# A change to a kernel

A Trainium2 kernel in Tile for eight cores. Each change is traced through the code before it is run; then its result is given, and at the end why.

## The inputs

From the reference program:

~~~python
D_MODEL = 1024
BATCH = 1
SEQ = 512
DEPTH = 1
CHUNK = 64
N_META = 16
LEAD_PAD = CHUNK - N_META
A_HEADS = 16
A_KV_HEADS = 4
A_GROUP = A_HEADS // A_KV_HEADS
A_HEAD_DIM = 64
WINDOW = 128
WINDOW_CHUNKS = WINDOW // CHUNK
G_HEADS = 8
G_DK = 128
G_DV = 128
CONV_K = 4
FFN_HIDDEN = -(-8 * D_MODEL // (3 * 256)) * 256
ALPHA = (2 * DEPTH) ** 0.25
BETA_INIT = (8 * DEPTH) ** -0.25
A_Q = A_HEADS * A_HEAD_DIM
A_KV = A_KV_HEADS * A_HEAD_DIM
G_QK = G_HEADS * G_DK
G_VW = G_HEADS * G_DV
SPLITS = (A_Q, A_KV, A_KV, G_QK, G_QK, G_VW, G_VW, G_HEADS, G_HEADS, D_MODEL, D_MODEL)
SPLIT_IDX = [int(i) for i in np.cumsum(SPLITS)[:-1]]
PROJ_WIDTH = int(sum(SPLITS))
CONV_CH = 2 * G_QK + G_VW
kernel_name = "hybrid_swa_sink_gdn_gated_merge_deepnorm"
_drawn_inputs = setup_float32
def setup_float32(seed: int = 0) -> dict:
    key = jax.random.key(0)
    ks = jax.random.split(key, 24)
    f32 = jnp.float32
    def nrm(k, shape, scale):
        return jax.random.normal(k, shape, f32) * scale
    dt = jnp.exp(jax.random.uniform(ks[9], (DEPTH, G_HEADS), f32, math.log(1e-3), math.log(1e-1)))
    return {
        'x': nrm(ks[0], (BATCH, SEQ, D_MODEL), 1.0),
        'meta': nrm(ks[1], (N_META, D_MODEL), 1.0),
        'ln_in_g': 1.0 + nrm(ks[2], (D_MODEL,), 0.02),
        'ln_in_b': nrm(ks[3], (D_MODEL,), 0.02),
        'w_in': nrm(ks[4], (DEPTH, D_MODEL, PROJ_WIDTH), D_MODEL ** -0.5),
        'b_in': nrm(ks[5], (DEPTH, PROJ_WIDTH), 0.02),
        'attn_sinks': nrm(ks[6], (DEPTH, A_HEADS), 1.0),
        'conv_w': nrm(ks[7], (DEPTH, CONV_K, CONV_CH), CONV_K ** -0.5),
        'a_log': jnp.log(jax.random.uniform(ks[8], (DEPTH, G_HEADS), f32, 1.0, 16.0)),
        'dt_bias': dt + jnp.log(-jnp.expm1(-dt)),
        'gdn_norm_g': 1.0 + nrm(ks[10], (DEPTH, G_DV), 0.02),
        'w_branch_a': nrm(ks[11], (DEPTH, A_Q, D_MODEL), BETA_INIT * A_Q ** -0.5),
        'w_branch_b': nrm(ks[12], (DEPTH, G_VW, D_MODEL), BETA_INIT * G_VW ** -0.5),
        'w_out': nrm(ks[13], (DEPTH, D_MODEL, D_MODEL), BETA_INIT * D_MODEL ** -0.5),
        'b_out': nrm(ks[14], (DEPTH, D_MODEL), 0.02),
        'ln1_g': 1.0 + nrm(ks[15], (DEPTH, D_MODEL), 0.02),
        'ln1_b': nrm(ks[16], (DEPTH, D_MODEL), 0.02),
        'w_ffn_in': nrm(ks[17], (DEPTH, D_MODEL, 2 * FFN_HIDDEN), D_MODEL ** -0.5),
        'w_ffn_out': nrm(ks[18], (DEPTH, FFN_HIDDEN, D_MODEL), BETA_INIT * FFN_HIDDEN ** -0.5),
        'ln2_g': 1.0 + nrm(ks[19], (DEPTH, D_MODEL), 0.02),
        'ln2_b': nrm(ks[20], (DEPTH, D_MODEL), 0.02),
    }
def setup_float32(seed=0):
    import zlib
    import numpy as np
    out = dict(_drawn_inputs(seed))
    spreads = {}
    factors = {'meta': 4.492,
     'ln_in_b': 2.799,
     'b_in': 8.0,
     'attn_sinks': 200.0,
     'gdn_norm_g': 27.684,
     'b_out': 3.285,
     'ln1_g': 2.746,
     'ln1_b': 2.758,
     'ln2_g': 22.744,
     'ln2_b': 23.696,
     'w_branch_a': 5.884}
    for name, (base, spread) in spreads.items():
        noise = np.random.default_rng([zlib.crc32(name.encode()), seed]).standard_normal(out[name].shape)
        drawn = base * np.exp(spread * noise) if base else spread * noise
        out[name] = __import__('jax').numpy.asarray(drawn.astype(out[name].dtype))
    for name, factor in factors.items():
        out[name] = (out[name] * factor).astype(out[name].dtype)
    return out
def setup_inputs():
    return {k: jnp.asarray(v).astype(jnp.bfloat16) for k, v in setup_float32(0).items()}
~~~

## The kernel

This version passes the check below. Parts that the changes do not touch are left out, as marked.

~~~python
from concourse import mybir
import concourse.bass as bass
BF = mybir.dt.bfloat16
F32 = mybir.dt.float32
AF = mybir.ActivationFunctionType
ALU = mybir.AluOpType
AX = mybir.AxisListType
GROUPS = [list(range(8))]
ALL = ("core_a", "core_b", "hbm")
ALPHA = 2.0 ** 0.25
NEG = -1.0e30
TAGS = {"w_k": ("w2k", 7), "w_v": ("w2k", 7), "w_q": ("w2k", 7), "w_aq": ("w2k", 7), "w_ga": ("w2k", 7), "w_gb": ("w2k", 7), "w_z": ("w2k", 7),
        "Y": ("Y", 4), "TT": ("TT", 4), "Tn": ("Tn", 2), "sg": ("sg", 2),
        "kTth": ("th", 2), "vTth": ("th", 2), "qTth": ("th", 2),
        "wakd": ("a2k", 3), "Qb": ("a2k", 3), "Pe": ("a2k", 3), "Pn": ("a2k", 3), "PT": ("a2k", 3),
        "tg": ("f2k", 2), "xc": ("f2k", 2), "y": ("f2k", 2),
        "w_branch_a": ("w16k", 1), "part": ("w16k", 1), "htk": ("x4k", 1), "act": ("x4k", 1)}
def input_shard_spec():
    return {"w_ffn_out": (None, ALL, None), "x": (None, ALL, None), "meta": (ALL, None), "attn_sinks": (None, ALL),
            "dt_bias": (None, ALL), "a_log": (None, ALL)}
class Timed:
    LAT = {"PE": 0.2, "ACT": 0.15, "DVE": 0.15, "POOL": 0.15}
    def __init__(self, eng, name, clk, cur):
        self.eng, self.name, self.clk, self.cur = eng, name, clk, cur
    def cost(self, op, a, k):
# ... lines 26 to 30 left out
        n = 1
        for d_ in aps[0].shape[1:]:
            n *= d_
        psum = any("PSUM" in str(x.space).upper() for x in aps)
        if self.name == "PE":
            return max(0.036, 0.00053 * n)
        if self.name == "ACT":
            cols = sum(hasattr(k.get(x), "free_size") for x in ("bias", "scale"))
            return 0.085 + 0.00072 * n + 0.093 * cols + (0.075 if "accum_out" in k else 0.0)
        if self.name == "DVE":
            if op == "tensor_reduce":
                n = 432
            return 0.065 + (0.00104 if psum else 0.00055) * n
        if ALU.pow in a:
            return 0.35 + 0.158 * n
        return 0.14 + 0.0019 * n
    def __getattr__(self, op):
        f = getattr(self.eng, op)
        def call(*a, **k):
            r = f(*a, **k)
            start = max(self.clk[self.name], self.cur["ready"])
            self.clk[self.name] = start + self.cost(op, a, k)
            self.cur["fin"] = max(self.cur["fin"], self.clk[self.name] + self.LAT[self.name])
            return r
        return call
def kernel(tc, ins, outs):
    nc = tc.nc
    pid = nc.partition_id()
    with tc.sbuf_pool(name="sb", bufs=1) as sb, tc.psum_pool(name="ps", bufs=8) as psm, tc.manual_schedule():
        build(tc, nc, pid, ins, outs[0], sb, psm)
def build(tc, nc, pid, ins, out, sb, psm):
# ... lines 62 to 64 left out
    V, S, G, PE, LD = Timed(nc.vector, "DVE", clk, cur), Timed(nc.scalar, "ACT", clk, cur), Timed(nc.gpsimd, "POOL", clk, cur), Timed(nc.tensor, "PE", clk, cur), nc.sync
    uid = [0]
    def T(shape, dt=BF, name="t"):
        uid[0] += 1
        if name in TAGS:
            tag, n_ = TAGS[name]
            return sb.tile(shape, dt, name=f"{name}_{uid[0]}", tag=tag, bufs=n_)
        return sb.tile(shape, dt, name=f"{name}_{uid[0]}")
    def P(dt=F32, name="p"):
        uid[0] += 1
        return psm.tile([128, 512 if dt == F32 else 1024], dt, name=f"{name}_{uid[0]}", tag="bank")
    def mm(o, l, r, start=True, stop=True, **kw):
        return PE.matmul(o, l, r, start=start, stop=stop, **kw)
    def after(inst, on):
        tc.add_manual_dep(inst.ins, on.ins.name, mybir.DependencyInfo(mybir.DependencyClass.Sync, mybir.DependencyReason.DATA), reason="hold")
    cps = lambda o_, i_: S.copy(o_, i_)
    cpv = lambda o_, i_: V.tensor_copy(o_, i_)
    hA, hB = T([128, 8, 264], name="hA"), T([128, 8, 264], name="hB")
    rya, rgt, ybr = T([128, 8, 64], name="rya"), T([128, 8, 128], name="rgt"), T([128, 8, 64], name="ybr")
    h1T = [T([128, 8, 256], name="h1T") for _ in range(2)]
    prc = [h[:].rearrange("p r f -> p (r f)")[:, 0:2048].rearrange("p (i c) -> p i c", i=2) for h in (hA, hB)]
    fin = h1T
    hAf = hA[:].rearrange("p r f -> p (r f)")
    hA2 = [hAf[:, i * 1056:(i + 1) * 1056].rearrange("p (r f) -> p r f", r=8) for i in range(2)]
    dsts = {"hA0": hA2[0], "hA1": hA2[1], "hB": hB[:], "rya": rya[:], "rgt": rgt[:], "ybr": ybr[:]}
    flat = [h[:].rearrange("p r f -> p (r f)") for h in h1T]
    for e_ in range(2):
        dsts[f"h10{e_}"] = flat[0][:, e_ * 1024:(e_ + 1) * 1024].rearrange("p (r f) -> p r f", r=8)
    dsts["h11"] = h1T[1][:]
    for i in range(2):
        dsts[f"pr0{i}"] = prc[0][:, i]
    dsts["fi0"] = fin[0][:]
    dsts["pr10"] = prc[1][:, 0]
    for hf in range(2):
        dsts[f"pr11{hf}"] = prc[1][:, 1, hf * 512:(hf + 1) * 512]
    for i in range(2):
        dsts[f"fi1{i}"] = fin[1][i * 64:(i + 1) * 64]
    with tc.collective(replica_groups=GROUPS, shared_outs=list(dsts.values()), sems=len(dsts)) as cc:
        sem = dict(zip(dsts, cc.sems))
        def send(key, src, **pat):
            inc = cc.remote_dma_broadcast_einops(dsts[key], src, remote_sem=sem[key], **pat)
            cc.wait_inc(sem[key], inc, acquire=[dsts[key]])
        xa = T([66, 1024], name="xa")
        rl = T([16, 128], name="rl")
# ... lines 109 to 112 left out
        V.memset(wz[:], 0.0)
        onesb = T([128, 128], BF, "onesb")
        V.memset(onesb[:], 1.0)
        kv = pid // 2
        LD.dma_start(out=xa[0:64, :], in_=ins["x"][0, :, :])
        S.preload_act_table_set("abs_reciprocal_sqrt_and_small")
        S.dma_start(out=xa[64:66, :], in_=ins["meta"][:, :])
        S.dma_start(out=rl[0:8, :], in_=ins["ln_in_g"].rearrange("(k p) -> k p", p=128))
        S.dma_start(out=rl[8:16, :], in_=ins["ln_in_b"].rearrange("(k p) -> k p", p=128))
        S.dma_start(out=r1[:, 66:67], in_=ins["dt_bias"][:, :])
        S.dma_start(out=r1[:, 67:68], in_=ins["a_log"][:, :])
        ident = T([128, 128], BF, "ident")
        G.affine_select(ident[:], onesb[:], pattern=[[-1, 128]], compare_op=ALU.is_equal, fill=0.0, base=0, channel_multiplier=1)
        G.dma_start(out=ra[0:4, :], in_=b_in[0, 1536:1536 + 4096].rearrange("(k c) -> k c", c=1024)[:, bass.ds(pid * 128, 128)])
        G.dma_start(out=ra[4:16, :], in_=ins["conv_w"][0].rearrange("j (k c) -> j k c", c=1024)[:, :, bass.ds(pid * 128, 128)])
        G.dma_start(out=r1[:, 0:64], in_=b_in[0:1, bass.ds(kv * 64 + 1280, 64)])
        with nc.allow_non_contiguous_dma(reason="single values"):
            G.dma_start(out=r1[:, 64:66].unsqueeze(2), in_=b_in[0:1, 5632:5648].rearrange("o (a c) -> o a c", c=8)[:, :, bass.ds(pid, 1)])
        def wsrc(off, width):
            return w_in[0, :, bass.ds(off, width)].rearrange("(k p) c -> p k c", p=128)
        def wload(col0, name):
            t_ = T([128, 8, 128], name=name)
            return t_, LD.dma_start(out=t_[:], in_=wsrc(pid * 128 + col0, 128))
        wv2 = T([128, 8, 66], name="wv2")
        LD.dma_start(out=wv2[:, :, 0:64], in_=wsrc(kv * 64 + 1280, 64))
        for i_ in range(2):
            with nc.allow_non_contiguous_dma(reason="two columns"):
                LD.dma_start(out=wv2[:, :, 64 + i_:65 + i_], in_=wsrc(pid + 5632 + 8 * i_, 1))
            if i_ == 0:
                w_k, _ = wload(2560, "w_k")
        epsa = T([128, 1], F32, "epsa")
        V.memset(epsa[:], 1e-5 / ALPHA ** 2)
        eps5 = T([128, 1], F32, "eps5")
        V.memset(eps5[:], 1e-5)
        mhalf = T([128, 16], F32, "mhalf")
        V.memset(mhalf[:], -0.5)
        mhalf2, mtmp = T([128, 16], F32, "mhalf2"), T([128, 16], F32, "mtmp")
        V.memset(mhalf2[:], 2.0)
# ... lines 151 to 155 left out
        for n_ in "kvq":
# ... lines 157 to 159 left out
        def spin(n, w=512):
            for _ in range(n):
                mm(warm[:, 0:w], wz[:, 0:128], wz[:, 0:w])
# ... lines 163 to 166 left out
        st = T([66, 2, 6], F32, "st")
        for hf in range(2):
            V.bn_stats(st[:, hf, :], xa[:, hf * 512:(hf + 1) * 512])
        mv = T([66, 2], F32, "mv")
        V.bn_aggr(mv[:], st[:])
        lv = T([66, 2], F32, "lv")
        S.activation(lv[:, 1:2], mv[:, 1:2], AF.Abs_reciprocal_sqrt, bias=eps5[0:66, :])
        cl = T([128, 16], F32, "cl")
        V.tensor_copy(cl[:], pl[:, 0:16])
# ... lines 176 to 178 left out
        for k0, k1 in ((0, 2), (2, 4), (4, 8)):
            hf = k0 // 4
            V.tensor_scalar(xn[hf][:, k0 * 128 - hf * 512:k1 * 128 - hf * 512], xa[:, k0 * 128:k1 * 128], mv[:, 0:1], lv[:, 1:2], ALU.subtract, ALU.mult)
            for k in range(k0, k1):
                PE.transpose(px[2 * hf + k % 2][:, k % 4 // 2 * 66:(k % 4 // 2 + 1) * 66], xn[hf][:, k % 4 * 128:(k % 4 + 1) * 128], ident[0:66, 0:66])
            spin(2 if k1 < 8 else 8, 128)
        for k in range(8):
            hf = k // 4
            d_, s_ = hs[hf][:, k % 4, :], px[2 * hf + k % 2][:, k % 4 // 2 * 66:(k % 4 // 2 + 1) * 66]
            if k % 2:
                last_hs = S.activation(d_, s_, AF.Identity, bias=cl[:, 8 + k:9 + k], scale=cl[:, k:k + 1])
            else:
                V.tensor_scalar(d_, s_, cl[:, k:k + 1], cl[:, 8 + k:9 + k], ALU.mult, ALU.add)
        S.preload_act_table_set("natural_log_exp_and_others")
        for i in range(2):
            send(f"hA{i}", hs[0][:, 2 * i:2 * i + 2, :].rearrange("p k t -> p (k t)"), repeat="R p f -> S p R f")
        send("hB", hs[1][:].rearrange("p k t -> p (k t)"), repeat="R p f -> S p R f")
        hv = [h.rearrange("p r (k t) -> p k r t", t=66) for h in (hA2[0], hA2[1], hB[:])]
        def H(k):
            return hv[min(k // 2, 2)][:, k - 2 * min(k // 2, 2)]
        def hall(k):
            return H(k)[:, :, 0:64]
        def hmeta(k):
            return H(k)[:, :, 64:66]
        def htok(k, r_):
            return H(k)[:, r_, 0:64]
        hmr = T([128, 8, 128], name="hmr")
        def hmr_copy(kh):
            k0, n_ = ((0, 2), (2, 2), (4, 4))[kh]
            V.tensor_copy(hmr[:, k0:k0 + n_, :].rearrange("p k (c r m) -> p k c r m", c=8, m=2),
                          hv[kh][:, :, :, 64:66].unsqueeze(2).to_broadcast([128, n_, 8, 8, 2]))
# ... lines 210 to 229 left out
        U = T([128, 128], BF, "U")
        G.affine_select(U[:], onesb[:], pattern=[[1, 128]], compare_op=ALU.is_ge, fill=0.0, base=0, channel_multiplier=-1)
        SL = T([128, 128], BF, "SL")
# ... lines 233 to 235 left out
        def blockdiag(b, name):
            t_ = T([128, 128], BF, name)
            n = 128 // b
            G.affine_select(t_[:].rearrange("p (a b) -> p a b", b=b), onesb[:].rearrange("p (a b) -> p a b", b=b),
                            pattern=[[-b, n], [0, b]], compare_op=ALU.is_ge, fill=0.0, base=0, channel_multiplier=1)
            G.affine_select(t_[:].rearrange("p (a b) -> p a b", b=b), t_[:].rearrange("p (a b) -> p a b", b=b),
                            pattern=[[b, n], [0, b]], compare_op=ALU.is_ge, fill=0.0, base=b - 1, channel_multiplier=-1)
            return t_
# ... lines 244 to 248 left out
        w_q, _ = wload(1536, "w_q")
        w_aq, _ = wload(0, "w_aq")
# ... lines 251 to 259 left out
        w_ga, _ = wload(5648, "w_ga")
        w_gb, _ = wload(6672, "w_gb")
        w_z, _ = wload(4608, "w_z")
# ... lines 263 to 265 left out
        def wfull(name):
            t_ = T([128, 8, 1024], name=name)
            for k in range(0, 8, 2):
                pieces.append(LD.dma_start(out=t_[:, k:k + 2, :], in_=ins[name][0, k * 128:(k + 2) * 128, :].rearrange("(k p) c -> p k c", p=128)))
            return t_
# ... lines 271 to 284 left out
        gb2 = [T([128, 2, 256], name="gb2") for _ in range(2)]
        rows_ = []
        for i_, n_ in enumerate(("g", "b")):
# ... lines 288 to 292 left out
        def half(k, s):
            return H(k)[:, 4 * s:4 * s + 4, :]
        pk2 = [P(name="pk") for _ in range(2)]
        def proj_k_part(s, ks):
            for k in ks:
                mm(pk2[s][:, 0:264], w_k[:, k, :], half(k, s), start=(k == 0), stop=(k == 7))
# ... lines 299 to 315 left out
        for e_ in clk:
            clk[e_] = 0.0
        free = [0.0] * 5
        KEEP = {"m": 0, "f": 1, "d": 2}
        PEN = {0: 0.0, 1: 0.05, 2: 0.1, 3: 0.1, 4: 0.1}
        due = {}
        def spawn(gen, prio, indep=False):
            th_ = dict(gen=gen, prio=prio, indep=indep, ready=cur["fin"], name=gen.__name__)
            r_ = next(gen)
            th_["eng"], th_["cond"] = (r_, None) if isinstance(r_, str) else r_
            threads.append(th_)
        def put(k_, v_=True):
            sh[k_] = v_
            cur["puts"].append(k_)
        def rel(b_, n=1):
            cur["rels"] += [b_] * n
        def B(b_, name, dt=F32):
            free.sort()
            free.pop(0)
            return P(dt, name)
        def got(*keys, bank=None, n=1):
            def cond():
                if any(k_ not in sh_t for k_ in keys):
                    return None
                c_ = max([sh_t[k_] for k_ in keys] + [0.0])
                if bank is not None:
                    if len(free) < n + KEEP[bank]:
                        return None
                    c_ = max(c_, sorted(free)[n - 1])
                return c_
            return cond
        def run():
            while threads:
# ... lines 349 to 377 left out
                else:
                    th_["eng"], th_["cond"] = (r_, None) if isinstance(r_, str) else r_
        def on_act():
            return max(clk["ACT"], cur["ready"]) <= max(clk["DVE"], cur["ready"])
        def cpa(o_, i_):
            (cps if on_act() else cpv)(o_, i_)
        def bc4(c_):
            return c_.unsqueeze(2).to_broadcast([128, 4, 128])
        def r4(p_):
            return p_[:, 0:512].rearrange("p (t c) -> p t c", t=4)
        def tl(a, t):
            return a[:, 16 + t * 128:16 + (t + 1) * 128]
        def evac_half(n_, s, ps, bcol, on_act):
            src = ps[:, 0:264].rearrange("p (r t) -> p r t", t=66)
            d_ = bufs[n_][:, 19 + 256 * s:19 + 256 * (s + 1)].rearrange("p (r t) -> p r t", t=64)
            m_ = bufs[n_][:, 3 + 8 * s:11 + 8 * s].rearrange("p (r t) -> p r t", t=2)
            if on_act:
                S.activation(d_, src[:, :, 0:64], AF.Identity, bias=bcol)
                S.activation(m_, src[:, :, 64:66], AF.Identity, bias=bcol)
            else:
                V.tensor_scalar(d_, src[:, :, 0:64], bcol, None, ALU.add)
                V.tensor_scalar(m_, src[:, :, 64:66], bcol, None, ALU.add)
        def proj_k():
            for s in range(2):
                yield "PE"
                put(f"k{s}", pk2[s])
        def conv_silu(n_, jc, out_, b_, prio):
            th = T([128, 528], name=out_ + "th")
            o_ = T([128, 528], name=out_)
            fin_ = cur["fin"]
            for s in range(2):
                spawn(conv_half(n_, jc, out_, b_, s, th, o_), prio)
                threads[-1]["ready"] = fin_
            sh[out_ + "_"] = o_
            yield "DVE", got(out_ + "0", out_ + "1")
            put(out_, o_)
        def conv_half(n_, jc, out_, b_, s, th, o_):
            c_ = slice(264 * s, 264 * s + 264)
            yield "PE", got(bank=b_)
            p_ = B("f", "pc")
            for j in range(4):
                mm(p_[:, 0:264], dg[:, j * 3 + jc, :], bufs[n_][:, 264 * s + j:264 * s + j + 264], start=(j == 0), stop=(j == 3))
            yield "ACT", got("tbl")
            S.activation(th[:, c_], p_[:, 0:264], AF.Tanh, scale=0.5)
            yield "DVE"
            V.scalar_tensor_tensor(o_[:, c_], th[:, c_], 1.0, p_[:, 0:264], ALU.add, ALU.mult)
            rel("f")
            put(f"{out_}{s}")
        def gbcast(mask, p_):
            for t in range(4):
                sl = slice(t * 128, (t + 1) * 128)
                for i in range(2):
                    mm(p_[:, sl], lah[:, i, t:t + 1].to_broadcast([128, 128]), U[:], start=(i == 0), stop=False)
                mm(p_[:, sl], ident[:], mask[:], start=False)
# ... lines 432 to 495 left out
        def decay_T():
            yield "PE", got("Dm1", bank="f")
            pET = B("f", "pET", BF)
            for t in range(4):
                PE.transpose(pET[:, t * 128:(t + 1) * 128], Dm[:, t, :], ident[:])
            yield "DVE"
            V.tensor_tensor(DmT[:], r4(pET), ident[:].unsqueeze(1).to_broadcast([128, 4, 128]), ALU.add)
            rel("f")
            put("DmT")
# ... lines 505 to 519 left out
        def keys_k():
# ... lines 521 to 553 left out
            NM = T([16, 1, 16], name="NM")
# ... lines 555 to 560 left out
        def k_norm(ve):
            yield "POOL"
            r = T([128, 5], F32, "r")
            G.tensor_tensor(r[:], ve[:], mhalf[:, 0:5], ALU.pow)
            put("r")
            yield "DVE"
            V.scalar_tensor_tensor(cV, beta, 0.5, r[:], ALU.mult, ALU.mult)
            put("cV")
        VK = T([128, 4, 256], name="VK")
# ... lines 570 to 606 left out
        AT = T([128, 4, 128], name="AT")
# ... lines 608 to 640 left out
        wakd = T([128, 8, 128], name="wakd")
# ... lines 642 to 654 left out
        def dense_full(names, who="dense_full"):
            for n_, w, t_ in names:
                due[who] = t_
                yield "PE", got("wakd" if n_ == "ak" else "cb", bank="d")
                p_ = B("d", "p" + n_)
                for k in range(8):
                    if k:
                        due[who] = t_ + k * 0.5
                        yield "PE"
                    mm(p_[:], w[:, k, :], hall(k), start=(k == 0), stop=(k == 7))
                put(n_, p_)
# ... lines 666 to 669 left out
        Qb = T([128, 8, 2, 64], name="Qb")
        sya = T([128, 8, 64], name="sya")
        sgt = T([128, 8, 2, 64], name="sgt")
        def pool_early():
            yield "POOL"
            for b in (8, 16, 32, 64):
                offm[b] = T([128, 128], BF, f"off{b}")
                G.tensor_tensor(offm[b][:], bd[2 * b][:], bd[b][:], ALU.subtract)
            put("offs")
            yield "POOL"
            G.tensor_copy(wakd[:].rearrange("p k (r c) -> p k r c", r=2), w_ak[:].unsqueeze(2).to_broadcast([128, 8, 2, 64]))
            put("wakd")
            yield "POOL"
            G.memset(Qb[:].rearrange("p a b c -> p (a b c)"), 0.0)
            put("Qb0")
        def scale_row():
            yield "POOL", got("Vw")
            G.tensor_scalar(rw[:], rw[:], 1.0 / ALPHA, None, ALU.mult)
            put("rwscaled")
# ... lines 689 to 701 left out
        def meta_keys():
            yield "PE", got("wakd", "cb", bank="f")
            pakm = B("f", "pakm")
            for k in range(8):
                mm(pakm[:, 0:16], wakd[:, k, :], hmeta(k), start=(k == 0), stop=(k == 7))
            mm(pakm[:, 16:18], onesb[0:1, :], r1[:, 68:70])
            yield "DVE"
            V.tensor_scalar(akT[:, 0:16], pakm[:, 0:16], cb[:, 3:4], None, ALU.add)
            for hh in range(2):
                V.tensor_copy(snk[hh * 64:(hh + 1) * 64, :], pakm[hh * 64:(hh + 1) * 64, 16 + hh:17 + hh])
            rel("f")
            put("akm")
        Pe = T([128, 8, 144], name="Pe")
# ... lines 715 to 789 left out
        def branches():
            yield "PE", got("gb", "rya", "ybr", bank="f", n=2)
            for h_ in range(2):
                for gi, (n_, W_, recv) in ((1, ("b", Wb, ybr)), (0, ("a", Wa, rya))):
# ... lines 794 to 801 left out
                    threads[-1]["ready"] = cur["fin"]
        def gated(n_, h_, pb_, gi):
            yield "DVE", got("rgt")
            m_ = mpart.get(h_)
# ... lines 806 to 819 left out
        def residual(e_):
            yield "PE", got("rwscaled", "ybn1" if e_ else "mq0", bank="f")
            pmx[e_] = B("f", "pmx")
            rr_ = [slice(hf * 64, (hf + 1) * 64) for hf in range(2)]
            for hf in range(2):
                mm(pmx[e_][rr_[hf], 0:256], onesb[0:1, 0:64], rw[:, hf * 512 + e_ * 256:hf * 512 + (e_ + 1) * 256], stop=False)
            for j in range(2):
                for hf in range(2):
                    mm(pmx[e_][rr_[hf], j * 128:(j + 1) * 128], hs[hf][:, 2 * e_ + j, 0:64], ident[:], start=False, stop=False)
        def gate_z():
            yield "ACT", got("z", "cb", "tbl")
            pz = sh["z"]
            tz, zb, zs = (T([128, 512], name=x) for x in ("tz", "zb", "zs"))
            S.activation(tz[:], pz[:], AF.Tanh, bias=hb[:, 3:4], scale=0.5)
            yield "DVE"
            V.tensor_scalar(zb[:], pz[:], hb[:, 4:5], hb[:, 5:6], ALU.mult, ALU.add)
            rel("d")
            yield "DVE"
            V.scalar_tensor_tensor(zs[:], tz[:], 1.0, zb[:], ALU.add, ALU.mult)
            put("zs", zs)
        def gates():
            for gi, n_ in enumerate(("ga", "gb")):
                yield "ACT", got(n_, "cb", "tbl")
                tg = T([128, 512], F32, "tg")
                S.activation(tg[:], sh[n_][:], AF.Tanh, bias=hb[:, gi:gi + 1], scale=0.5)
                rel("d")
                yield "DVE"
                V.tensor_scalar(sgt[:, :, gi, :], tg[:].rearrange("p (s c) -> p s c", c=64), 0.5 / ALPHA, 0.5 / ALPHA, ALU.mult, ALU.add)
            send("rgt", sgt[:].rearrange("p s a c -> p s (a c)"), rearrange="R p S f -> S p R f")
            cur["fin"] += 1.2
            put("rgt")
        offm = {}
        def off_blocks(key, R, n, NT):
            b = 8
            while b < R:
                yield "POOL", got("offs")
                o_ = T([R, n, R], name=f"offT{b}")
                G.tensor_tensor(o_[:], NT[:], offm[b][0:R, 0:R].unsqueeze(1).to_broadcast([R, n, R]), ALU.mult)
                put(f"off{key}_{b}", o_)
                b *= 2
        def inverse(key, R, n, Nn, lead):
            I_ = ident[0:R, 0:R]
            W_ = n * R
            cp0, cp1 = (cpv, cps) if lead else (cps, cpv)
            e0 = "DVE"
            def bc(m_):
                return m_[0:R, 0:R].unsqueeze(1).to_broadcast([R, n, R])
            def v3(p_):
                return p_[0:R, 0:W_].rearrange("p (n c) -> p n c", n=n)
            def cols():
                return [(i, slice(i * R, (i + 1) * R)) for i in range(n)]
            def two():
                return B("m", "pi"), B("m", "pi")
# ... lines 873 to 902 left out
            Y, TT = T([R, n, R], name="Y"), T([R, n, R], name="TT")
# ... lines 904 to 907 left out
            while True:
# ... lines 909 to 918 left out
                if not last:
# ... lines 920 to 923 left out
                    TT = TT2
# ... lines 925 to 934 left out
                Y = T([R, n, R], name="Y")
# ... lines 936 to 1008 left out
        amod = T([128, 16], BF, "amod")
        sel = T([128, 2, 32], BF, "sel")
        am64, am32 = T([128, 64], F32, "am64"), T([128, 32], F32, "am32")
        selq = T([128, 4, 64], BF, "selq")
        pair2, pair4 = (T([128, 128], F32, x) for x in ("pair2", "pair4"))
        am8 = T([128, 128], F32, "am8")
        am4, pairq = T([64, 16], F32, "am4"), T([64, 64], F32, "pairq")
        def tail_consts():
# ... lines 1017 to 1019 left out
            for i in range(2):
                V.tensor_copy(sel[:, i, i * 16:(i + 1) * 16], amod[:])
            yield "DVE"
            V.tensor_reduce(am64[:], ident[:].rearrange("p (r a) -> p a r", a=64), axis=AX.X, op=ALU.max)
            V.tensor_scalar(pair2[:].rearrange("p (r a) -> p r a", a=64), am64[:].unsqueeze(1).to_broadcast([128, 2, 64]), 1.0 / 1024, None, ALU.mult)
            yield "DVE"
            yield "DVE"
            V.tensor_scalar(am8[:], bd[8][:], 1.0 / 1024, None, ALU.mult)
            yield "DVE"
            V.tensor_reduce(am32[:], ident[:].rearrange("p (r a) -> p a r", a=32), axis=AX.X, op=ALU.max)
            V.tensor_scalar(pair4[:].rearrange("p (r a) -> p r a", a=32), am32[:].unsqueeze(1).to_broadcast([128, 4, 32]), 1.0 / 1024, None, ALU.mult)
        ybs = T([128, 8, 64], name="ybs")
        def merge_yb():
# ... lines 1033 to 1040 left out
            rel("f")
            send("ybr", ybs[:], rearrange="R p S f -> S p R f")
            cur["fin"] += 1.2
            put("ybr")
        cur.update(ready=0.0, fin=0.0)
        spawn(decay(), 0)
        spawn(proj_k(), 0, indep=True)
        spawn(keys_k(), 0)
        spawn(tail_consts(), 4)
        spawn(dense(), 3, indep=True)
        spawn(dense_full((("z", w_z, 28.0), ("ga", w_ga, 32.0), ("gb", w_gb, 35.0))), 4, indep=True)
        spawn(pool_early(), 0)
        spawn(v_nat(), 1)
# ... lines 1054 to 1067 left out
        for e_ in range(2):
# ... lines 1069 to 1071 left out
        for e_, ks in ((0, range(4)), (1, range(4)), (0, range(4, 6)), (0, range(6, 8)), (1, range(4, 8))):
            for k in ks:
                for hf in range(2):
                    mm(pmx[e_][hf * 64:(hf + 1) * 64, 0:256], mg[:, k, :], Wo[:, k, hf * 512 + e_ * 256:hf * 512 + (e_ + 1) * 256], start=False, stop=(k == 7))
        warm = P(name="warm2")
        xn1 = T([128, 512], BF, "xn1")
        e1 = T([128, 2, 2], F32, "e1")
        for e_ in range(2):
            S.activation(xn1[:, e_ * 256:(e_ + 1) * 256], pmx[e_][:, 0:256], AF.Square, accum_out=e1[:, e_, 1:2])
            V.tensor_reduce(e1[:, e_, 0:1], pmx[e_][:, 0:256], axis=AX.X, op=ALU.add)
        ms1 = P(name="pm1")
        spin(4, 128)
        for e_ in range(2):
            mm(ms1[:, 0:2], pair2[:], e1[:, e_, :], start=(e_ == 0), stop=(e_ == 1))
        rr1 = T([128, 3], F32, "rr1")
        V.tensor_scalar(rr1[:, 0:1], ms1[:, 0:1], ms1[:, 0:1], ms1[:, 1:2], ALU.mult, ALU.subtract)
        S.activation(rr1[:, 2:3], rr1[:, 0:1], AF.Abs_reciprocal_sqrt, bias=epsa[:], scale=-1.0)
        S.preload_act_table_set("silu_and_others")
        xc = [T([128, 256], F32, "xc") for _ in range(2)]
# ... lines 1091 to 1093 left out
        def kk(k):
            return ((k % 4) // 2) * 4 + (k // 4) * 2 + k % 2
        def h1_copy(g, e_):
            src = ph[e_][:, 0:256].rearrange("p (j h t) -> p h j t", j=2, h=2)[:, :, :, g * 32:(g + 1) * 32]
            V.tensor_copy(h1s[g][:, 4 * e_:4 * e_ + 4, :].rearrange("p (h j) t -> p h j t", h=2), src)
            if g == 0:
                send(f"h10{e_}", h1s[0][:, 4 * e_:4 * e_ + 4, :].rearrange("p k t -> p (k t)"), repeat="R p f -> S p R f")
        for e_ in range(2):
            V.scalar_tensor_tensor(xc[e_][:], pmx[e_][:, 0:256], ms1[:, 0:1], gb1[:, 0, e_ * 256:(e_ + 1) * 256], ALU.subtract, ALU.mult)
            if e_:
                h1_copy(0, 0)
            V.scalar_tensor_tensor(xn1[:, e_ * 256:(e_ + 1) * 256], xc[e_][:], rr1[:, 2:3], gb1[:, 1, e_ * 256:(e_ + 1) * 256], ALU.mult, ALU.add)
            for j in range(2):
                PE.transpose(ph[e_][:, j * 128:(j + 1) * 128], xn1[:, (2 * e_ + j) * 128:(2 * e_ + j + 1) * 128], ident[:])
        h1_copy(0, 1)
        for e_ in range(2):
            h1_copy(1, e_)
        send("h11", h1s[1][:].rearrange("p k t -> p (k t)"), repeat="R p f -> S p R f")
        spin(12, 128)
        V.tensor_reduce(am4[:], ident[0:64, 0:64].rearrange("p (t q) -> p t q", q=4), axis=AX.X, op=ALU.max)
        V.tensor_scalar(pairq[:].rearrange("p (t q) -> p t q", q=4), am4[:].unsqueeze(2).to_broadcast([64, 16, 4]), 1.0 / 1024, None, ALU.mult)
        G.memset(selq[:].rearrange("p q f -> p (q f)"), 0.0)
        for q in range(4):
            G.tensor_copy(selq[:, q, :].rearrange("p (t q) -> p t q", q=4)[:, :, q], amod[:])
        h1q = T([128, 2, 2, 64], name="h1q")
        for i in range(2):
            for j in range(2):
                for e_ in range(2):
                    G.tensor_copy(h1q[:, i, j].rearrange("p (t h e) -> p e h t", h=2, e=2)[:, e_],
                                  h1s[1][:].rearrange("p (e h j) t -> p e j h t", h=2, j=2)[:, e_, j, :, i * 16:(i + 1) * 16])
        wfx = T([128, 8, 128], name="wfx")
        act_ = T([128, 2, 3, 256], name="act")
        act = [act_[:, g] for g in range(2)]
        part_ = T([128, 2, 2, 1024], name="part")
        part = [part_[:, g] for g in range(2)]
        h1v = {}
        for k in range(8):
            h1v[0, k] = flat[0][:, (kk(k) // 4) * 1024:(kk(k) // 4 + 1) * 1024].rearrange("p (r k i a) -> p k i r a", r=8, k=4, i=2)[:, kk(k) % 4]
            h1v[1, k] = flat[1].rearrange("p (r k i a) -> p k i r a", r=8, k=8, i=2)[:, kk(k)]
        order = sorted(range(8), key=kk)
        G.tensor_copy(wfx[:, :, 0:96], wfg[:, :, 256:352])
        G.tensor_copy(wfx[:, :, 96:128], wfu[:, :, 320:352])
        def ffn_in(g, f, mid=None, between=None):
            fs = slice(f * 128, f * 128 + 128)
            pgg, puu = P(name="pgg"), P(name="puu")
            def step(p_, w_, n_):
                mm(p_[:, 0:256], w_[:, order[n_], fs], h1v[g, order[n_]], start=(n_ == 0), stop=(n_ == 7))
            early = range(4) if (g, f) == (0, 0) else ()
            for n_ in early:
                step(pgg, wfg, n_)
            for n_ in early:
                step(puu, wfu, n_)
            for n_ in range(len(early), 8):
                step(pgg, wfg, n_)
            sg = T([128, 256], F32, "sg")
            S.activation(sg[:], pgg[:, 0:256], AF.Silu)
            for n_ in range(len(early), 8):
                if n_ == 2 and mid is not None:
                    mid()
                step(puu, wfu, n_)
            if between is not None:
                between()
            V.tensor_tensor(act[g][:, f, :], puu[:, 0:256], sg[:], ALU.mult)
        def ffn_in_rest():
            pgg = [P(name="pgg") for _ in range(2)]
            sg = [T([128, 256], F32, "sg") for _ in range(2)]
            for g in range(2):
                for n_, k in enumerate(order):
                    mm(pgg[g][:, 0:256], wfx[:, k, :], h1v[g, k], start=(n_ == 0), stop=(n_ == 7))
                S.activation(sg[g][0:96, :], pgg[g][0:96, 0:256], AF.Silu)
                V.tensor_tensor(act[g][64:96, 2, :], pgg[g][96:128, 0:256], sg[g][64:96, :], ALU.mult)
            puu = P(name="puu")
            for n_, k in enumerate(order):
                for g in range(2):
                    mm(puu[g * 64:(g + 1) * 64, 0:256], wfu[:, k, 256:320], h1v[g, k], start=(n_ == 0), stop=(n_ == 7))
            for g in range(2):
                V.tensor_tensor(act[g][0:64, 2, :], puu[g * 64:(g + 1) * 64, 0:256], sg[g][0:64, :], ALU.mult)
        def out_mm(p_, g, i, f, cs, start, stop):
            R = 128 if f < 2 else 96
            mm(p_[:, 0:cs.stop - cs.start], act[g][0:R, f, i * 128:(i + 1) * 128], wfo[0:R, f, cs], start=start, stop=stop)
        def evac(e_, d_, s_):
            if e_ == "D":
                V.tensor_scalar(d_, s_, 1.0 / ALPHA, None, ALU.mult)
            else:
                S.activation(d_, s_, AF.Copy, scale=1.0 / ALPHA)
        def halves():
            return [(P(name="pf"), slice(hf * 512, (hf + 1) * 512)) for hf in range(2)]
        def out_first(g, i, fs):
            ps = halves()
            for p_, cs in ps:
                for n_, f in enumerate(fs):
                    out_mm(p_, g, i, f, cs, n_ == 0, False)
            return ps
        def out_last(g, i, f, ps, engines):
            for (p_, cs), e_ in zip(ps, engines):
                out_mm(p_, g, i, f, cs, False, True)
                evac(e_, part[g][:, i, cs], p_[:])
        def res_a():
            pfin = P(name="pfin")
            for q in range(4):
                qs = slice(q * 32, (q + 1) * 32)
                for j in range(2):
                    mm(pfin[qs, j * 128:(j + 1) * 128], h1s[0][:, kk(2 * q + j), :], ident[:], start=(j == 0), stop=False, tile_position=(0, q * 32))
            return pfin
        def sum_a(pfin):
            for i in range(2):
                for q in range(4):
                    mm(pfin[q * 32:(q + 1) * 32, 0:256], sel[:, i, :], prc[0][:, i, q * 256:(q + 1) * 256], start=False, stop=(i == 1), tile_position=(0, q * 32))
        def res_b(i):
            pfin = P(name="pfin")
            for j in range(2):
                mm(pfin[0:64, j * 128:(j + 1) * 128], h1q[:, i, j], ident[:], start=(j == 0), stop=False)
            return pfin
        def sum_b(i, pfin, qs):
            for q in qs:
                mm(pfin[0:64, 0:256], selq[:, q, :], prc[1][:, i, q * 256:(q + 1) * 256], start=False, stop=(q == 3))
        def norm(key, pfin, R, pairm, on_act):
            src = pfin[0:R, 0:256]
            gb = gb2[0 if R == 128 else 1]
            yb_ = T([R, 256], BF, "yb_")
            e_ = T([R, 2], F32, "e")
            S.activation(yb_[:], src, AF.Square, accum_out=e_[:, 1:2])
            V.tensor_reduce(e_[:, 0:1], src, axis=AX.X, op=ALU.add)
            yield
            pm_ = P(name="pmh")
            mm(pm_[0:R, 0:2], pairm[:], e_[:])
            yield
            rr = T([R, 3], F32, "rr")
            V.tensor_scalar(rr[:, 0:1], pm_[0:R, 0:1], pm_[0:R, 0:1], pm_[0:R, 1:2], ALU.mult, ALU.subtract)
            if on_act:
                S.activation(rr[:, 2:3], rr[:, 0:1], AF.Abs_reciprocal_sqrt, bias=epsa[0:R, :], scale=-1.0)
            else:
                V.tensor_scalar(rr[:, 1:2], rr[:, 0:1], -1.0, 1e-5 / ALPHA ** 2, ALU.mult, ALU.add)
                G.tensor_tensor(rr[:, 2:3], rr[:, 1:2], mhalf[0:R, 0:1], ALU.pow)
            y = T([R, 256], F32, "y")
            yield
            V.scalar_tensor_tensor(y[:], src, pm_[0:R, 0:1], gb[0:R, 0, :], ALU.subtract, ALU.mult)
            yield
            V.scalar_tensor_tensor(yb_[:], y[:], rr[:, 2:3], gb[0:R, 1, :], ALU.mult, ALU.add)
            yield lambda: send(key, yb_[:], repeat="R p f -> S p R f")
        for f in range(2):
            ffn_in(0, f)
        ffn_in_rest()
        for i in range(2):
            out_last(0, i, 2, out_first(0, i, (0, 1)), "AD")
            send(f"pr0{i}", part[0][:, i], rearrange="R (S a) c -> S (R a) c")
        ffn_in(1, 0)
        pa_ = res_a()
        na = norm("fi0", pa_, 128, pair4, False)
        sum_a(pa_)
        next(na)
        ffn_in(1, 1, lambda: next(na), lambda: (next(na), next(na)))
        next(na)()
        ps1 = out_first(1, 0, (0, 2))
        out_last(1, 0, 1, ps1, "AA")
        send("pr10", part[1][:, 0], rearrange="R (S a) c -> S (R a) c")
        quarters = [slice(0, 512), slice(512, 768), slice(768, 1024)]
        for cs, e_ in zip(quarters, "DDA"):
            p_ = P(name="pf")
            for f in (0, 2, 1):
                out_mm(p_, 1, 1, f, cs, f == 0, f == 1)
            evac(e_, part[1][:, 1, cs], p_[:, 0:cs.stop - cs.start])
            if cs.start != 512:
                hf = cs.start // 512
                send(f"pr11{hf}", part[1][:, 1, hf * 512:(hf + 1) * 512], rearrange="R (S a) c -> S (R a) c")
        S.preload_act_table_set("abs_reciprocal_sqrt_and_small")
        pb_ = [res_b(i) for i in range(2)]
        warm = P(name="warm3")
        spin(6, 128)
        sum_b(0, pb_[0], range(4))
        n0 = norm("fi10", pb_[0], 64, pairq, True)
        n1 = norm("fi11", pb_[1], 64, pairq, True)
        next(n0)
        sum_b(1, pb_[1], (0, 1))
        sum_b(1, pb_[1], (2, 3))
        next(n1)
        next(n0)
        next(n0)
        next(n0)
        next(n1)
        next(n1)
        next(n0)()
        next(n1)
        next(n1)()
        for q in range(4):
            LD.dma_start(out=out[0].rearrange("(r g t) (q c) -> g q t r c", r=8, g=2, q=4)[0, q], in_=fin[0][q * 32:(q + 1) * 32, :, :])
        for i in range(2):
            (LD if i else nc.scalar).dma_start(out=out[0].rearrange("(r g i t) (q c) -> g i t q r c", r=8, g=2, i=2, q=4)[1, i].rearrange("t q r c -> (t q) r c"), in_=dsts[f"fi1{i}"])
~~~

## The check

Each version is built for the chip and then run in the instruction-level simulator with its race detector on. The run must end, and the outputs must be finite and agree with the reference within bounds. A version can fail by a data race, a semaphore race, a deadlock, NaN or inf, wrong values, a read of memory that it has not written, or a refusal by the build. The simulator fills memory that was never written with NaN and refuses most reads of bytes that still belong to an earlier tile. Tile gives a tile its slot at its first write; tiles of one tag take their slots in the order in which the code first writes them, while other ready work may be reordered; a deadlock over slots is found when the kernel is built.

## Change 1, to the kernel above

~~~diff
--- before.py
+++ after.py
@@ -82,7 +82,7 @@
     hA, hB = T([128, 8, 264], name="hA"), T([128, 8, 264], name="hB")
     rya, rgt, ybr = T([128, 8, 64], name="rya"), T([128, 8, 128], name="rgt"), T([128, 8, 64], name="ybr")
     h1T = [T([128, 8, 256], name="h1T") for _ in range(2)]
-    prc = [h[:].rearrange("p r f -> p (r f)")[:, 0:2048].rearrange("p (i c) -> p i c", i=2) for h in (hA, hB)]
+    prc = [h[:].rearrange("p r f -> p (r f)")[:, 0:2 * w_].rearrange("p (i c) -> p i c", i=2) for h, w_ in ((hA, 1024), (hB, 1032))]
     fin = h1T
     hAf = hA[:].rearrange("p r f -> p (r f)")
     hA2 = [hAf[:, i * 1056:(i + 1) * 1056].rearrange("p (r f) -> p r f", r=8) for i in range(2)]
@@ -94,9 +94,9 @@
     for i in range(2):
         dsts[f"pr0{i}"] = prc[0][:, i]
     dsts["fi0"] = fin[0][:]
-    dsts["pr10"] = prc[1][:, 0]
-    for hf in range(2):
-        dsts[f"pr11{hf}"] = prc[1][:, 1, hf * 512:(hf + 1) * 512]
+    PR1 = {"pr10": (0, slice(0, 1028)), "pr110": (1, slice(0, 512)), "pr111": (1, slice(512, 1030))}
+    for n_, (i, cs) in PR1.items():
+        dsts[n_] = prc[1][:, i, cs]
     for i in range(2):
         dsts[f"fi1{i}"] = fin[1][i * 64:(i + 1) * 64]
     with tc.collective(replica_groups=GROUPS, shared_outs=list(dsts.values()), sems=len(dsts)) as cc:
@@ -1112,6 +1112,8 @@
         spin(12, 128)
         V.tensor_reduce(am4[:], ident[0:64, 0:64].rearrange("p (t q) -> p t q", q=4), axis=AX.X, op=ALU.max)
         V.tensor_scalar(pairq[:].rearrange("p (t q) -> p t q", q=4), am4[:].unsqueeze(2).to_broadcast([64, 16, 4]), 1.0 / 1024, None, ALU.mult)
+        selm = T([128, 64], F32, "selm")
+        V.tensor_scalar(selm[:].rearrange("p (t q) -> p t q", q=4), amod[:].unsqueeze(2).to_broadcast([128, 16, 4]), 1.0 / 1024, None, ALU.mult)
         G.memset(selq[:].rearrange("p q f -> p (q f)"), 0.0)
         for q in range(4):
             G.tensor_copy(selq[:, q, :].rearrange("p (t q) -> p t q", q=4)[:, :, q], amod[:])
@@ -1124,7 +1126,7 @@
         wfx = T([128, 8, 128], name="wfx")
         act_ = T([128, 2, 3, 256], name="act")
         act = [act_[:, g] for g in range(2)]
-        part_ = T([128, 2, 2, 1024], name="part")
+        part_ = T([128, 2, 2, 1032], name="part")
         part = [part_[:, g] for g in range(2)]
         h1v = {}
         for k in range(8):
@@ -1171,11 +1173,15 @@
         def out_mm(p_, g, i, f, cs, start, stop):
             R = 128 if f < 2 else 96
             mm(p_[:, 0:cs.stop - cs.start], act[g][0:R, f, i * 128:(i + 1) * 128], wfo[0:R, f, cs], start=start, stop=stop)
-        def evac(e_, d_, s_):
-            if e_ == "D":
+        def evac(e_, d_, s_, sum_=None):
+            if e_ == "A":
+                S.activation(d_, s_, AF.Copy, scale=1.0 / ALPHA, **({} if sum_ is None else {"accum_out": sum_}))
+            elif sum_ is None:
                 V.tensor_scalar(d_, s_, 1.0 / ALPHA, None, ALU.mult)
             else:
-                S.activation(d_, s_, AF.Copy, scale=1.0 / ALPHA)
+                V.tensor_scalar(d_, s_, 1.0 / ALPHA, 0.0, ALU.mult, ALU.add, accum_out=sum_)
+        def row_sums(a, i, n):
+            return a[:, i, 1024:1024 + 2 * n].bitcast(F32)
         def halves():
             return [(P(name="pf"), slice(hf * 512, (hf + 1) * 512)) for hf in range(2)]
         def out_first(g, i, fs):
@@ -1185,9 +1191,9 @@
                     out_mm(p_, g, i, f, cs, n_ == 0, False)
             return ps
         def out_last(g, i, f, ps, engines):
-            for (p_, cs), e_ in zip(ps, engines):
+            for n_, ((p_, cs), e_) in enumerate(zip(ps, engines)):
                 out_mm(p_, g, i, f, cs, False, True)
-                evac(e_, part[g][:, i, cs], p_[:])
+                evac(e_, part[g][:, i, cs], p_[:], row_sums(part[1], i, 2)[:, n_:n_ + 1] if g else None)
         def res_a():
             pfin = P(name="pfin")
             for q in range(4):
@@ -1207,74 +1213,89 @@
         def sum_b(i, pfin, qs):
             for q in qs:
                 mm(pfin[0:64, 0:256], selq[:, q, :], prc[1][:, i, q * 256:(q + 1) * 256], start=False, stop=(q == 3))
-        def norm(key, pfin, R, pairm, on_act):
-            src = pfin[0:R, 0:256]
-            gb = gb2[0 if R == 128 else 1]
-            yb_ = T([R, 256], BF, "yb_")
-            e_ = T([R, 2], F32, "e")
+        def norm_a(pfin):
+            src = pfin[:, 0:256]
+            yb_ = T([128, 256], BF, "yb_")
+            e_ = T([128, 2], F32, "e")
             S.activation(yb_[:], src, AF.Square, accum_out=e_[:, 1:2])
             V.tensor_reduce(e_[:, 0:1], src, axis=AX.X, op=ALU.add)
             yield
             pm_ = P(name="pmh")
-            mm(pm_[0:R, 0:2], pairm[:], e_[:])
+            mm(pm_[:, 0:2], pair4[:], e_[:])
             yield
-            rr = T([R, 3], F32, "rr")
-            V.tensor_scalar(rr[:, 0:1], pm_[0:R, 0:1], pm_[0:R, 0:1], pm_[0:R, 1:2], ALU.mult, ALU.subtract)
-            if on_act:
-                S.activation(rr[:, 2:3], rr[:, 0:1], AF.Abs_reciprocal_sqrt, bias=epsa[0:R, :], scale=-1.0)
-            else:
-                V.tensor_scalar(rr[:, 1:2], rr[:, 0:1], -1.0, 1e-5 / ALPHA ** 2, ALU.mult, ALU.add)
-                G.tensor_tensor(rr[:, 2:3], rr[:, 1:2], mhalf[0:R, 0:1], ALU.pow)
-            y = T([R, 256], F32, "y")
+            rr = T([128, 3], F32, "rr")
+            V.tensor_scalar(rr[:, 0:1], pm_[:, 0:1], pm_[:, 0:1], pm_[:, 1:2], ALU.mult, ALU.subtract)
+            V.tensor_scalar(rr[:, 1:2], rr[:, 0:1], -1.0, 1e-5 / ALPHA ** 2, ALU.mult, ALU.add)
+            G.tensor_tensor(rr[:, 2:3], rr[:, 1:2], mhalf[:, 0:1], ALU.pow)
+            y = T([128, 256], F32, "y")
+            V.scalar_tensor_tensor(y[:], src, pm_[:, 0:1], gb2[0][:, 0, :], ALU.subtract, ALU.mult)
             yield
-            V.scalar_tensor_tensor(y[:], src, pm_[0:R, 0:1], gb[0:R, 0, :], ALU.subtract, ALU.mult)
+            V.scalar_tensor_tensor(yb_[:], y[:], rr[:, 2:3], gb2[0][:, 1, :], ALU.mult, ALU.add)
+            send("fi0", yb_[:], repeat="R p f -> S p R f")
             yield
-            V.scalar_tensor_tensor(yb_[:], y[:], rr[:, 2:3], gb[0:R, 1, :], ALU.mult, ALU.add)
-            yield lambda: send(key, yb_[:], repeat="R p f -> S p R f")
+        def norm_b(i, pfin, n_):
+            src = pfin[0:64, 0:256]
+            pm_, pv_ = P(name="pmh"), P(name="pvh")
+            yb_ = T([64, 256], BF, "yb_")
+            rr, y = T([64, 3], F32, "rr"), T([64, 256], F32, "y")
+            mm(pm_[0:64, 0:1], pairq[:], rres[:, i:i + 1], stop=False)
+            for c in range(n_):
+                mm(pm_[0:64, 0:1], selm[:], row_sums(prc[1], i, n_)[:, c:c + 1], start=False, stop=(c == n_ - 1))
+            yield
+            S.activation(yb_[:], src, AF.Square, accum_out=rr[:, 1:2])
+            V.tensor_scalar(rr[:, 0:1], pm_[0:64, 0:1], pm_[0:64, 0:1], 1e-5 / ALPHA ** 2, ALU.mult, ALU.subtract)
+            V.scalar_tensor_tensor(y[:], src, pm_[0:64, 0:1], gb2[1][0:64, 0, :], ALU.subtract, ALU.mult)
+            yield
+            mm(pv_[0:64, 0:1], pairq[:], rr[:, 1:2])
+            S.activation(rr[:, 2:3], pv_[0:64, 0:1], AF.Abs_reciprocal_sqrt, bias=rr[:, 0:1], scale=-1.0)
+            V.scalar_tensor_tensor(yb_[:], y[:], rr[:, 2:3], gb2[1][0:64, 1, :], ALU.mult, ALU.add)
+            send(f"fi1{i}", yb_[:], repeat="R p f -> S p R f")
+            yield
         for f in range(2):
             ffn_in(0, f)
         ffn_in_rest()
+        prs = P(name="prs")
+        for i in range(2):
+            for j in range(2):
+                mm(prs[0:64, i:i + 1], h1q[:, i, j], onesb[:, 0:1], start=(j == 0), stop=(j == 1))
+        rres = T([64, 2], F32, "rres")
+        V.tensor_copy(rres[:], prs[0:64, 0:2])
         for i in range(2):
             out_last(0, i, 2, out_first(0, i, (0, 1)), "AD")
-            send(f"pr0{i}", part[0][:, i], rearrange="R (S a) c -> S (R a) c")
+            send(f"pr0{i}", part[0][:, i, 0:1024], rearrange="R (S a) c -> S (R a) c")
         ffn_in(1, 0)
         pa_ = res_a()
-        na = norm("fi0", pa_, 128, pair4, False)
+        na = norm_a(pa_)
         sum_a(pa_)
         next(na)
-        ffn_in(1, 1, lambda: next(na), lambda: (next(na), next(na)))
-        next(na)()
+        ffn_in(1, 1, lambda: next(na), lambda: next(na))
+        next(na)
         ps1 = out_first(1, 0, (0, 2))
         out_last(1, 0, 1, ps1, "AA")
-        send("pr10", part[1][:, 0], rearrange="R (S a) c -> S (R a) c")
+        send("pr10", part[1][:, 0, 0:1028], rearrange="R (S a) c -> S (R a) c")
         quarters = [slice(0, 512), slice(512, 768), slice(768, 1024)]
         for cs, e_ in zip(quarters, "DDA"):
             p_ = P(name="pf")
             for f in (0, 2, 1):
                 out_mm(p_, 1, 1, f, cs, f == 0, f == 1)
-            evac(e_, part[1][:, 1, cs], p_[:, 0:cs.stop - cs.start])
-            if cs.start != 512:
-                hf = cs.start // 512
-                send(f"pr11{hf}", part[1][:, 1, hf * 512:(hf + 1) * 512], rearrange="R (S a) c -> S (R a) c")
+            n_ = quarters.index(cs)
+            evac(e_, part[1][:, 1, cs], p_[:, 0:cs.stop - cs.start], row_sums(part[1], 1, 3)[:, n_:n_ + 1])
+            if n_ != 1:
+                k_ = f"pr11{min(n_, 1)}"
+                send(k_, part[1][:, 1, PR1[k_][1]], rearrange="R (S a) c -> S (R a) c")
         S.preload_act_table_set("abs_reciprocal_sqrt_and_small")
         pb_ = [res_b(i) for i in range(2)]
         warm = P(name="warm3")
         spin(6, 128)
         sum_b(0, pb_[0], range(4))
-        n0 = norm("fi10", pb_[0], 64, pairq, True)
-        n1 = norm("fi11", pb_[1], 64, pairq, True)
+        n0, n1 = norm_b(0, pb_[0], 2), norm_b(1, pb_[1], 3)
         next(n0)
         sum_b(1, pb_[1], (0, 1))
         sum_b(1, pb_[1], (2, 3))
         next(n1)
-        next(n0)
-        next(n0)
-        next(n0)
-        next(n1)
-        next(n1)
-        next(n0)()
-        next(n1)
-        next(n1)()
+        for _ in range(2):
+            next(n0)
+            next(n1)
         for q in range(4):
             LD.dma_start(out=out[0].rearrange("(r g t) (q c) -> g q t r c", r=8, g=2, q=4)[0, q], in_=fin[0][q * 32:(q + 1) * 32, :, :])
         for i in range(2):
~~~

### Trace

1. Hunks in order.
 - `prc`: the hB view widens from 2 x 1024 to 2 x 1032 columns; hA keeps 2 x 1024.
 - `dsts`: pr10 becomes hB row 0, columns 0:1028; pr110 row 1, 0:512; pr111 row 1, 512:1030. The number of keys, and so of semaphores, is unchanged.
 - New SBUF tile `selm` [128,64] F32, made by VectorE from `amod`.
 - `part_` widens to [128,2,2,1032].
 - `evac` may emit a row sum; `row_sums` is an F32 view of the columns from 1024.
 - `out_last` passes a sum column when g = 1.
 - `norm` splits into `norm_a` (fi0) and `norm_b` (fi10, fi11), which adds a bank `pvh`.
 - New PSUM tile `prs`, new SBUF tile `rres`.
 - The send slices, the loop over quarters and the `next` calls change.

2. Do the new receive areas fit and stay apart? hB has 8*264 = 2112 columns and 2*1032 = 2064. The flat ranges are pr10 0..1027, pr110 1032..1543, pr111 1544..2061. They are disjoint and inside hB. The source and destination widths match: 1028 from `part[1][:, 0, 0:1028]`; 512 and 518 from `PR1[k_][1]`. For pr0 the destination is `prc[0][:, i]`, 1024 wide, and its source is now cut to `0:1024`.

3. Could a peer still read hB columns 2048..2061 as the early hidden state when pr111 lands? Those columns belong to r = 7 (1848..2111), a block the old destination already overlapped, read through the same `hall` and `half` operands as its lower columns. A pr1 send needs `act[1]`, which needs h11 from every core; each core's h1 needs the merged branches from the projections that read hB. The end of each projection's consumer chain is partly left out (dense, branches), so that part is not guessed at. The new columns share their matmul operands with old ones, so they gain no later reader.

4. Are the sums aligned and written before they are sent? An F32 view at bf16 column 1024 of row (g, i) starts at byte 2*(g*2064 + i*1032 + 1024), a multiple of 4; in hB, 2*(1032*i + 1024) is too. For i = 0, `out_last(1, 0, 1, ps1, "AA")` runs n_ = 0 and 1, writing 1024:1026 and 1026:1028, then pr10 sends 0:1028. For i = 1, trip n_ = 0 (D) writes 0:512 and 1024:1026 and sends pr110; n_ = 1 (D) writes 512:768 and 1026:1028 and sends nothing; n_ = 2 (A) writes 768:1024 and 1028:1030, and `min(2, 1)` picks pr111 with 512:1030. No sent byte is unwritten.

5. Are the accumulating forms legal? `S.activation(... AF.Copy, ..., accum_out)` gives the sum of the fp32 results along the free dimension; the Trainium skill's ScalarE activation tables page says the accumulator does that. On VectorE the form is multiply by 1/ALPHA, then add 0.0, with `accum_out`. Whether op1 is read as an elementwise add of zero or as the reduction operator, the result is the scaled sum. The input is PSUM; both outputs are SBUF, bf16 and F32. The accumulator read follows on the same engine, and its consumer is a DMA that Tile orders through the tile's bytes.

6. Who orders the receives before the reads? `cc.wait_inc(sem[key], inc, acquire=[dsts[key]])` acquires the whole key area. `row_sums(prc[1], 0, 2)` reads 1024:1028 inside pr10; `row_sums(prc[1], 1, 3)` reads 1024:1030 inside pr111. Each key still has one send and one semaphore.

7. Is the mean right? The residual in bank i is `h1q[:, i, j]` transposed through `ident`, so its row sum over 256 columns is the two `h1q` matmuls against `onesb[:, 0:1]`: `prs[0:64, i]`. `pairq` then adds the four q rows of each t and divides by 1024. `selm[p, 4t+q] = amod[p, t]/1024`; `selq` places the same `amod[:, t]` at 4t+q, so the selector adds the same peers' rows. The two or three sums together cover columns 0..1023 once. The sums precede the bf16 rounding of the parts; averaged over 1024 columns that shift is negligible.

8. Is the variance right? `rr[:,0:1]` = mean*mean - eps. `rr[:,1:2]` is the row's sum of squares; `pv_` is E[x^2]. The activation takes -E[x^2] + mean^2 - eps = -(var + eps), and the reciprocal root of its absolute value is the wanted one. The bias is a [64,1] F32 pointer. `y` uses `pm_` as the mean and `gb2[1]` rows 0:64, as the old code did for R = 64.

9. PSUM groups: `prs` holds two groups in one bank. The i = 1 start clears written bits, but group i = 0 ended with j = 1 and only data is read from it; the Trainium skill's PSUM page says bits, not data, are cleared. `pm_` opens with pairq (`start` default True, `stop=False`) and closes at c = n_-1; nothing else uses that bank. For n_ = 2 the stops are at c = 1, for n_ = 3 at c = 2. Different K (64, then 128) with the same 64 output partitions is a normal accumulation.

10. Banks: in the tail pb0, pb1, warm3, pm0, pm1, pv0, pv1 are written in that order, seven tiles on eight slots. The older `pf` tiles are freed by evacuations that wait on none of these. At `prs`, the two pgg and puu tiles are live or draining. No cycle appears. ScalarE Square and VectorE `y` both read pb_i; Tile serializes same-bank pairs of engines.

11. SBUF tags: `part` in "w16k" grows to 8256 bytes against 16384 for `w_branch_a`, so the slot keeps its size. "f2k" has two slots: y is first written by norm_a, then n0, then n1; n1's waits for norm_a's y, whose last reader comes before the fi0 send. `selm` adds 256 bytes and `rres` one small tile, while two `e` tiles go; the total cannot be formed.

12. Generators: norm_a has four yields and four calls (before `ffn_in`, mid, between, after). `between` runs before the last act multiply, and needs `pm_`, written at mid. norm_b has three yields: one call plus two loop trips. Both sends run before the output DMAs, so fi10 and fi11 are acquired.

13. Names and operands: `amod` is written in tail_consts (partly left out), and `sel` reads it there, well before `selm`. `h1q` is filled by GpSimd before `prs`. `rres` is written before norm_b. The F32 matmuls pair F32 with F32, the bf16 one bf16 with bf16. `yb_` is overwritten by VectorE after Square, a tracked write after write.

14. Weighing: no fault was reached. The riskiest new access is the F32 read of hB at 1024:1030, closed by the pr111 acquire over 512:1030 and by all three sums being written before that send. The remaining doubts are the builder's checks on the accumulating forms and the unseen space total. The forecast is a pass.

Verdict before the run: it passes the check (chance of passing: 88 in 100).

### Result

The version produced NaN or inf.

~~~text
concourse.bass_interp.WorkerFailure: Worker process crashed during simulation: 1 (exit code 1), 2 (exit code 1), 3 (exit code 1), 4 (exit code 1), 6 (exit code 1), 7 (exit code 1), 8 (exit code 1)
Worker 1 raised bass_rust.NonfiniteError: part_355_1565 has 1 nan elements, 0.006079766536964981%
(The other workers' errors are in this exception's `raised`, and on stderr.)
~~~

## Trying a fix

Worker 1's message reports 1 nan element in `part_355_1565`, 0.00608 percent, so 16448 elements were read. That is 16 x 1028: one receiver's sixteen rows of the new `pr10` source, `part[1][:, 0, 0:1028]`. `evac` put F32 sums into columns 1024:1028 through `row_sums(...).bitcast(F32)`, and the send then reads those bytes as bf16. The low half of a finite F32 word is an arbitrary bit pattern; with eight set exponent bits it reads as NaN or inf. The `bitcast(F32)` line set this off; `pr111` with 1024:1030 has the same slip. The other workers' errors are not shown. A repair must make every sent element a finite bf16 number. Accumulating in a separate F32 tile and copying rounded bf16 sums beside the parts does so for both messages, without changing the dtype of any remote buffer.

~~~diff
--- before.py
+++ after.py
@@ -95,5 +95,5 @@
         dsts[f"pr0{i}"] = prc[0][:, i]
     dsts["fi0"] = fin[0][:]
-    PR1 = {"pr10": (0, slice(0, 1028)), "pr110": (1, slice(0, 512)), "pr111": (1, slice(512, 1030))}
+    PR1 = {"pr10": (0, slice(0, 1026)), "pr110": (1, slice(0, 512)), "pr111": (1, slice(512, 1027))}
     for n_, (i, cs) in PR1.items():
         dsts[n_] = prc[1][:, i, cs]
@@ -1113,5 +1113,5 @@
         V.tensor_reduce(am4[:], ident[0:64, 0:64].rearrange("p (t q) -> p t q", q=4), axis=AX.X, op=ALU.max)
         V.tensor_scalar(pairq[:].rearrange("p (t q) -> p t q", q=4), am4[:].unsqueeze(2).to_broadcast([64, 16, 4]), 1.0 / 1024, None, ALU.mult)
-        selm = T([128, 64], F32, "selm")
+        selm = T([128, 64], BF, "selm")
         V.tensor_scalar(selm[:].rearrange("p (t q) -> p t q", q=4), amod[:].unsqueeze(2).to_broadcast([128, 16, 4]), 1.0 / 1024, None, ALU.mult)
         G.memset(selq[:].rearrange("p q f -> p (q f)"), 0.0)
@@ -1182,5 +1182,5 @@
                 V.tensor_scalar(d_, s_, 1.0 / ALPHA, 0.0, ALU.mult, ALU.add, accum_out=sum_)
         def row_sums(a, i, n):
-            return a[:, i, 1024:1024 + 2 * n].bitcast(F32)
+            return a[:, i, 1024:1024 + n]
         def halves():
             return [(P(name="pf"), slice(hf * 512, (hf + 1) * 512)) for hf in range(2)]
@@ -1194,5 +1194,5 @@
             for n_, ((p_, cs), e_) in enumerate(zip(ps, engines)):
                 out_mm(p_, g, i, f, cs, False, True)
-                evac(e_, part[g][:, i, cs], p_[:], row_sums(part[1], i, 2)[:, n_:n_ + 1] if g else None)
+                evac(e_, part[g][:, i, cs], p_[:], rs[:, n_:n_ + 1] if g else None)
         def res_a():
             pfin = P(name="pfin")
@@ -1260,4 +1260,5 @@
                 mm(prs[0:64, i:i + 1], h1q[:, i, j], onesb[:, 0:1], start=(j == 0), stop=(j == 1))
         rres = T([64, 2], F32, "rres")
+        rs = T([128, 5], F32, "rs")
         V.tensor_copy(rres[:], prs[0:64, 0:2])
         for i in range(2):
@@ -1273,5 +1274,6 @@
         ps1 = out_first(1, 0, (0, 2))
         out_last(1, 0, 1, ps1, "AA")
-        send("pr10", part[1][:, 0, 0:1028], rearrange="R (S a) c -> S (R a) c")
+        V.tensor_copy(row_sums(part[1], 0, 2), rs[:, 0:2])
+        send("pr10", part[1][:, 0, PR1["pr10"][1]], rearrange="R (S a) c -> S (R a) c")
         quarters = [slice(0, 512), slice(512, 768), slice(768, 1024)]
         for cs, e_ in zip(quarters, "DDA"):
@@ -1280,5 +1282,7 @@
                 out_mm(p_, 1, 1, f, cs, f == 0, f == 1)
             n_ = quarters.index(cs)
-            evac(e_, part[1][:, 1, cs], p_[:, 0:cs.stop - cs.start], row_sums(part[1], 1, 3)[:, n_:n_ + 1])
+            evac(e_, part[1][:, 1, cs], p_[:, 0:cs.stop - cs.start], rs[:, 2 + n_:3 + n_])
+            if n_ == 2:
+                V.tensor_copy(row_sums(part[1], 1, 3), rs[:, 2:5])
             if n_ != 1:
                 k_ = f"pr11{min(n_, 1)}"
~~~

Columns 1024:1026 and 1024:1027 now hold real bf16 values, copied before their sends, and `selm` as bf16 holds 1/1024 exactly. Rounding a sum near 32 row deviations and dividing by 1024 costs about what rounding the parts costs on average. New risks are one small tile, an odd 515-column message, and a group that mixes an F32 matmul with bf16 ones. The VectorE accumulating form and the tail have not been shown to run. A pass is likely. Chance of passing: 84 in 100.

The patched version passed the check.

The pass confirms that bf16 sums beside the parts satisfy the check, and that the tail, the mixed accumulation group and the odd 515-column message run. It was not run on a chip. It does not measure the rounding estimate. The patch removes the fp32 low halves from both messages and keeps the change's three sends, with narrower slices for the two that carry sums. The sentence above that a repair must make every sent element a finite bf16 number is too strict: it holds only while the send reads bf16. Sending those bytes in a dtype in which they are finite, such as the sums as F32, would also meet the rule. It gives up fp32 precision in the sent sums, and each summed message now waits for a VectorE copy.

## Why change 1 failed

The deciding rule is that the source of a `rearrange` send, as here, must in this simulator be finite in the dtype in which the send reads it; it comes from the message. A bf16 pattern is a NaN when its eight exponent bits are all ones and its mantissa is nonzero: 254 of 65536 patterns, about one in 258. Before the change `part` held only bf16 values written by `evac`, so every sent element was a real number.

On a chip only the checker objects: source and destination are both bf16, so no cast arises, the Trainium skill's DMA page gives memcpy as the default operation, and the F32 matmul would read the bits back intact (not run).

The trace in hindsight. Step 4 stopped short: what it states is true, but it left out the question that decides. It tested the F32 view for 4-byte alignment and for being written, and ended "No sent byte is unwritten", without asking what the send reads those bytes as. `part_` is made with `T([128, 2, 2, 1032], name="part")`, whose default is BF, and the send has no bitcast. The printed check lists "NaN or inf" among the ways in which a version fails. With 128 x 2 sums in pr10 and 128 x 3 in pr111, a core sends 640 low halves. If their bit patterns are spread evenly, about one in 258 is a NaN, which is roughly two and a half per core.

Step 6 repeats the omission on the receive side: it orders the reads of `row_sums(prc[1], ...)` and does not ask for the dtype of the transfer. Step 14 called that read the riskiest access, and closed it by ordering alone.

To carry over. When fp32 values are packed by bitcast into a bf16 tile that is then sent, check the dtype in which the send reads them: low halves form bf16 NaN patterns about once in 258, and this simulator rejects them. Count the halves to see how likely one is.
